# A change to a kernel

A Trainium2 kernel in Tile. Each change is traced through the code before it is run; then its result is given, and at the end why.

## The inputs

From the reference program:

~~~python
D_MODEL = 1024
BATCH = 1
SEQ = 1024
DEPTH = 2
CTX_LEN = 256
GRID_W = 64
N_MIXERS = 4
MLP_HIDDEN = 4 * D_MODEL
N_MOD = 6
NORM_EPS = 1e-6
NEG_INF = -1e30
ATTN_HEADS = 16
ATTN_KV_HEADS = 4
ATTN_GROUP = ATTN_HEADS // ATTN_KV_HEADS
HEAD_DIM = D_MODEL // ATTN_HEADS
WINDOW = 128
ATTN_BLOCK = 128
ROPE_BASE = 10000.0
ROPE_AXIS_DIM = HEAD_DIM // 2
ROPE_FREQS = ROPE_AXIS_DIM // 2
GLA_HEADS = 4
GLA_KEY_DIM = D_MODEL // 2
GLA_VAL_DIM = D_MODEL
GLA_DK = GLA_KEY_DIM // GLA_HEADS
GLA_DV = GLA_VAL_DIM // GLA_HEADS
GLA_GATE_RANK = 16
GLA_TAU = 16.0
SCAN_CHUNK = 64
RWKV_HEAD_SIZE = 64
RWKV_HEADS = D_MODEL // RWKV_HEAD_SIZE
RWKV_DECAY_RANK = 64
RWKV_AAA_RANK = 64
RWKV_GATE_RANK = 128
RWKV_LN_EPS = 64e-5
L2_EPS = 1e-12
HGRN_EXPAND = 128
HGRN_HEADS = D_MODEL // HGRN_EXPAND
HGRN_FORGET_DIM = HGRN_HEADS * HGRN_EXPAND
HGRN_IN_DIM = D_MODEL // HGRN_HEADS
N_ATTN_LAYERS = (DEPTH + 3) // N_MIXERS
N_GLA_LAYERS = (DEPTH + 2) // N_MIXERS
~~~

The reference program's inputs, by name, type and shape:

~~~text
x: float32 [1, 1024, 1024]
c: float32 [1, 1024]
ctx: float32 [1, 256, 1024]
c_ctx: float32 [1024]
w_mod: float32 [2, 1024, 6144]
b_mod: float32 [2, 6144]
g_pre_mix: float32 [2, 1024]
g_post_mix: float32 [2, 1024]
g_pre_mlp: float32 [2, 1024]
g_post_mlp: float32 [2, 1024]
w_mlp_in: float32 [2, 1024, 4096]
w_mlp_out: float32 [2, 4096, 1024]
attn_w_qkv: float32 [1, 1024, 1536]
attn_w_o: float32 [1, 1024, 1024]
attn_sink: float32 [1, 16]
gla_w_in: float32 [1, 1024, 3072]
gla_w_gate_down: float32 [1, 2, 1024, 16]
gla_w_gate_up: float32 [1, 2, 16, 512]
gla_gate_bias: float32 [1, 2, 512]
gla_g_norm: float32 [1, 256]
gla_w_o: float32 [1, 1024, 1024]
rwkv_mix: float32 [0, 6, 1024]
rwkv_w_rkv: float32 [0, 3, 1024, 1024]
rwkv_w0: float32 [0, 2, 1024]
rwkv_w_down: float32 [0, 2, 1024, 64]
rwkv_w_up: float32 [0, 2, 64, 1024]
rwkv_a0: float32 [0, 2, 1024]
rwkv_a_down: float32 [0, 2, 1024, 64]
rwkv_a_up: float32 [0, 2, 64, 1024]
rwkv_g_down: float32 [0, 1024, 128]
rwkv_g_up: float32 [0, 128, 1024]
rwkv_k_k: float32 [0, 1024]
rwkv_k_a: float32 [0, 1024]
rwkv_r_k: float32 [0, 16, 64]
rwkv_ln_w: float32 [0, 1024]
rwkv_ln_b: float32 [0, 1024]
rwkv_w_o: float32 [0, 1024, 1024]
hgrn_w_in: float32 [0, 1024, 3072]
hgrn_w_f: float32 [0, 2, 1024, 1024]
hgrn_lb: float32 [2, 1024]
hgrn_g_norm: float32 [0, 128]
hgrn_w_o: float32 [0, 1024, 1024]
~~~

## The kernel

This version passes the check below. Parts that the changes do not touch are left out, as marked.

~~~python
import math
from contextlib import ExitStack
import numpy as np
import concourse.bass as bass
import concourse.tile as tile
from concourse import mybir
from concourse.masks import make_identity
F32 = mybir.dt.float32
F32R = mybir.dt.float32r
AF = mybir.ActivationFunctionType
ALU = mybir.AluOpType
PSUM = bass.MemoryType.PSUM
DRAM = bass.MemoryType.DRAM
P = 128
D = 1024
KT = D // P
SEQ = 1024
CTX = 256
NC_T = CTX // P
NL_T = SEQ // P
NT = NC_T + NL_T
HID = 4096
HEADS = 16
KVH = 4
HD = 64
GRID_W = 64
EPS = 1e-6
BIG = 1e30
GH = 4
DK = 128
DV = 256
RANK = 16
TAU = 16.0
SLOTS = 46
class Acts:
    def __init__(self, kb, groups):
        self.kb, self.groups = kb, groups
        self.at = {i: (g, n) for g, grp in enumerate(groups) for n, i in enumerate(grp)}
        self.slots = [None] * len(groups)
    def alloc(self, g):
        if self.slots[g] is None:
            w = P * len(self.groups[g])
            per = 1024 // w
            self.slots[g] = [
                [self.kb.u((P, per, w), F32R, f"a{part}") for _ in range(KT // per)] for part in "hl"
            ]
        return self.slots[g]
    def pieces(self, i):
        g, n = self.at[i]
        sl = self.alloc(g)
        per = KT // len(sl[0])
        ts = slice(P * n, P * (n + 1))
        return [(per * j, per * (j + 1), sl[0][j][:, :, ts], sl[1][j][:, :, ts]) for j in range(len(sl[0]))]
    def group(self, g, k):
        sl = self.slots[g]
        per = KT // len(sl[0])
        return tuple(sl[part][k // per][:, k % per, :] for part in range(2))
    def tile(self, i, k):
        g, n = self.at[i]
        return tuple(a[:, P * n : P * (n + 1)] for a in self.group(g, k))
class Backbone:
    def __init__(self, es, tc, t, out):
        self.tc, self.nc, self.t, self.out = tc, tc.nc, t, out
        self.n = 0
        self.cp = es.enter_context(tc.tile_pool(name="cp", bufs=1))
        self.sm = es.enter_context(tc.tile_pool(name="sm", bufs=4))
        self.up = es.enter_context(tc.tile_pool(name="up", bufs=SLOTS))
        self.hp = es.enter_context(tc.tile_pool(name="hp", bufs=4))
        self.pp = es.enter_context(tc.tile_pool(name="pp", bufs=1, space=PSUM))
        self.dp = es.enter_context(tc.tile_pool(name="dp", bufs=1, space=DRAM))
    def nm(self, s):
        self.n += 1
        return f"{s}_{self.n}"
    def u(self, shape=(P, 1024), dt=F32, s="u"):
        free = int(np.prod(shape[1:]))
        tl = self.up.tile([P, 1024], dt, tag="u", name=self.nm(s))
        if len(shape) == 3:
            return tl[:, :free].rearrange("p (a b) -> p a b", a=shape[1])
        return tl[:, :free]
    def half(self, s="h", dt=F32):
        return self.hp.tile([P, 512], dt, tag="half", name=self.nm(s))
    def small(self, w, s="sm"):
        return self.sm.tile([P, w], F32, tag=f"s{w}", name=self.nm(s), bufs=8)
    def const(self, shape, s, dt=F32, tag=None):
        return self.cp.tile(list(shape), dt, tag=tag or s, name=s)
    def ps2(self, s="s"):
        return self.pp.tile([P, 1024], F32, tag="s", name=self.nm(s), bufs=2)
    def ps1(self, s="b"):
        return self.pp.tile([P, 512], F32, tag="b", name=self.nm(s), bufs=4)
    def split(self, src, hi, lo):
        self.nc.scalar.copy(hi, src)
        self.nc.vector.tensor_tensor(lo, src, hi.bitcast(F32), op=ALU.subtract)
    def weight(self, srcs, s="w"):
        raw = self.u(s=s + "r")
        for sl, ap in srcs:
            dst = raw[sl] if not callable(sl) else sl(raw)
            self.nc.sync.dma_start(dst, ap)
        hi, lo = self.u(dt=F32R, s=s + "h"), self.u(dt=F32R, s=s + "l")
        self.split(raw, hi, lo)
        return hi, lo
    def mm3(self, out, a, b, start, stop):
        mm = self.nc.tensor.matmul
        mm(out, a[0], b[0], start=start, stop=False)
        mm(out, a[0], b[1], start=False, stop=False)
        mm(out, a[1], b[0], start=False, stop=stop)
    def rstd(self, ss, w, inv_n):
        nc = self.nc
        r = self.small(w, "rs")
        nc.gpsimd.tensor_scalar(r, ss, inv_n, EPS, ALU.mult, ALU.add)
        nc.gpsimd.tensor_tensor(r, r, self.mhalf[:, :w], op=ALU.pow)
        return r
    def consts(self):
        nc, t = self.nc, self.t
        self.ident = self.const([P, P], "ident")
        make_identity(nc, self.ident)
        self.mhalf = self.const([P, 4], "mhalf")
        nc.gpsimd.memset(self.mhalf, -0.5)
        rows = self.half("rows")[:40, :P]
        nc.sync.dma_start(rows[0:16, :], t["g_pre_mix"].rearrange("l (k p) -> (l k) p", p=P))
        nc.sync.dma_start(rows[16:32, :], t["g_pre_mlp"].rearrange("l (k p) -> (l k) p", p=P))
        nc.sync.dma_start(rows[32:40, :], t["gla_gate_bias"].rearrange("o d (k p) -> (o d k) p", p=P))
        crow = self.half("crow")[:16, :P]
        nc.sync.dma_start(crow[0:8, :], t["c"].rearrange("o (k p) -> (o k) p", p=P))
        nc.sync.dma_start(crow[8:16, :], t["c_ctx"].rearrange("(k p) -> k p", p=P))
        nc.scalar.activation(crow, crow, AF.Silu)
        pc = self.ps1()
        nc.tensor.transpose(pc[:, 0:16], crow, self.ident[:16, :16])
        nc.tensor.transpose(pc[:, 16:56], rows, self.ident[:40, :40])
        self.cT = self.const([P, KT, 32], "cT")
        nc.gpsimd.memset(self.cT, 0.0)
        nc.vector.tensor_copy(self.cT[:, :, 0:2], pc[:, 0:16].rearrange("p (s k) -> p k s", s=2))
        self.cols = self.const([P, 40], "cols")
        nc.vector.tensor_copy(self.cols, pc[:, 16:56])
    def mod_start(self, l, g):
        nc, t = self.nc, self.t
        st = {"l": l, "g": g, "k": 0, "ps": self.ps1("mod")}
        return st
    def mod_step(self, st):
        nc = self.nc
        k, g, l = st["k"], st["g"], st["l"]
        wm = []
        for h in range(2):
            raw = self.u(s="wm")
            c0 = 2048 * g + 1024 * h
            nc.sync.dma_start(raw, self.t["w_mod"][l, P * k : P * (k + 1), c0 : c0 + 1024])
            wm.append(raw)
        for j in range(4):
            nc.tensor.matmul(
                st["ps"][32 * j : 32 * (j + 1), :],
                self.cT[:, k, :],
                wm[j // 2][:, 512 * (j % 2) : 512 * (j % 2 + 1)],
                start=(k == 0),
                stop=(k == KT - 1),
                tile_position=(0, 32 * j),
            )
        st["k"] += 1
        if st["k"] == KT:
            self.mod_end(st)
    def mod_end(self, st):
        nc, t = self.nc, self.t
        l, g = st["l"], st["g"]
        rows = self.half("brow")
# ... lines 163 to 168 left out
        nc.vector.tensor_add(m, st["ps"], rows)
# ... lines 170 to 189 left out
    def modcols(self, l, which, shift, scale):
        nc = self.nc
        G = self.const([P, 2, KT], f"G{l}{which}")
        S = self.const([P, 2, KT], f"S{l}{which}")
# ... lines 194 to 199 left out
        return G, S
    def gate_rows(self, l, which, s):
        nc = self.nc
        gm = self.gm[l, 1 + which]
        row = self.u(s="grow")
        for j in range(2):
            r = 32 * (2 * which + j) + s
            pb = self.ps1("grow")
            nc.tensor.matmul(pb, self.ident[:, r : r + 1].to_broadcast([P, P]), gm, start=True, stop=True)
            nc.scalar.copy(row[:, 512 * j : 512 * (j + 1)], pb)
        return row
    def pre_norm(self, x, l, which, s, dst):
        nc = self.nc
        G, S = self.pre[l, which]
        xn = self.u(s="xn")
        ss = self.small(1, "ss")
        nc.scalar.activation(xn, x, AF.Square, accum_out=ss)
        r = self.rstd(ss, 1, 1.0 / D)
        nc.vector.tensor_scalar(xn, x, r, None, ALU.mult)
        h = self.u((P, KT, P), s="h")
        for q in range(2):
            pt = self.ps1("xt")
            for k in range(4):
                kk = 4 * q + k
                nc.tensor.transpose(pt[:, P * k : P * (k + 1)], xn[:, P * kk : P * (kk + 1)], self.ident)
            for k in range(4):
                kk = 4 * q + k
                src = pt[:, P * k : P * (k + 1)]
                sc, sh = G[:, s, kk : kk + 1], S[:, s, kk : kk + 1]
                if k % 2 == 0:
                    nc.scalar.activation(h[:, kk, :], src, AF.Identity, scale=sc, bias=sh)
                else:
                    nc.vector.tensor_scalar(h[:, kk, :], src, sc, sh, ALU.mult, ALU.add)
        for k0, k1, hi, lo in dst:
            self.split(h[:, k0:k1, :], hi, lo)
    def post_norm(self, y, x, grow):
        nc = self.nc
        o = self.u(s="xo")
        ss = self.small(1, "ss")
        nc.scalar.activation(o, y, AF.Square, accum_out=ss)
        r = self.rstd(ss, 1, 1.0 / D)
        nc.vector.scalar_tensor_tensor(o, y, r, grow, ALU.mult, ALU.mult)
        nc.gpsimd.tensor_tensor(o, o, x, op=ALU.add)
        return o
    def x_in(self, i):
        t = self.t
        x = self.u(s="x")
        src = t["ctx"][0, P * i : P * (i + 1), :] if i < NC_T else t["x"][0, P * (i - NC_T) : P * (i - NC_T + 1), :]
        self.nc.sync.dma_start(x, src)
        return x
    def attn_consts(self):
        nc, t = self.nc, self.t
        self.rope = self.const([P, 2, NL_T, 32], "rope")
# ... lines 253 to 255 left out
        self.nsink = self.const([P, HEADS], "nsink")
        nc.vector.tensor_scalar(self.nsink, sk, -1.0, None, ALU.mult)
        self.mask = self.const([P, 768], "mask")
# ... lines 259 to 269 left out
        q, kv = [], []
# ... lines 271 to 278 left out
    def qkv_tile(self, i, h, wq, wkv):
        nc = self.nc
        pq, pkv = self.ps2("q"), self.ps1("kv")
        for k in range(KT):
            a = h.tile(i, k)
            for n in range(2):
                sl = slice(512 * n, 512 * (n + 1))
                self.mm3(pq[:, sl], a, (wq[k][0][:, sl], wq[k][1][:, sl]), k == 0, k == KT - 1)
            self.mm3(pkv, a, wkv[k], k == 0, k == KT - 1)
        q = self.u(s="q")
        for p in range(2):
            nc.scalar.activation(
                q[:, 512 * p : 512 * (p + 1)].rearrange("p (i b d) -> p i b d", i=4, b=2),
                pq[:, 512 * p : 512 * (p + 1)].rearrange("p (b i d) -> p i b d", b=2, i=4),
                AF.Copy,
                scale=-(HD**-0.5),
            )
        kv = self.half("k")
        nc.scalar.copy(kv, pkv)
        v = self.v[i // 4][:, i % 4, :]
        nc.gpsimd.tensor_copy(v, kv[:, 256:512])
        k_ = kv[:, 0:256]
        if i >= NC_T:
            q, k_ = self.rotate(q, 16, i - NC_T), self.rotate(k_, 4, i - NC_T)
        qT = self.u((P, 8, P), s="qT")
        for g in range(2):
            pt = self.ps1("qt")
            for c in range(4):
                cc = 4 * g + c
                nc.tensor.transpose(pt[:, P * c : P * (c + 1)], q[:, P * cc : P * (cc + 1)], self.ident)
            dst = qT[:, 4 * g : 4 * (g + 1), :]
            src = pt.rearrange("p (a b) -> p a b", a=4)
            if g == 0:
                nc.vector.tensor_copy(dst, src)
            else:
                nc.scalar.copy(dst, src)
        self.qT[i] = qT
        pt = self.ps1("kt")
        for p in range(2):
            nc.tensor.transpose(pt[:, P * p : P * (p + 1)], k_[:, P * p : P * (p + 1)], self.ident)
        for p in range(2):
            nc.vector.tensor_copy(self.kslice(p, i, 1), pt[:, P * p : P * (p + 1)])
    def kslice(self, p, i, n):
        if i < NC_T:
            return self.kTc[:, p, P * i : P * (i + n)]
        return self.kTl[p][:, P * (i - NC_T) : P * (i - NC_T + n)]
    def rotate(self, x, nh, b):
        nc = self.nc
        o = self.u(s="rot") if nh == 16 else self.half("rk")[:, :256]
        w = 32 * nh
        t1 = self.half("t1")[:, :w]
        t2 = self.half("t2")[:, :w]
        def half(ap, i):
            v = ap.rearrange("p (g two f) -> p g two f", two=2, f=16)[:, :, i, :]
            return v.rearrange("p (h a) f -> p h a f", a=2)
        def tab(c):
            v = self.rope[:, c, b, :].rearrange("p (a f) -> p a f", a=2)
            return v.unsqueeze(1).to_broadcast([P, nh, 2, 16])
        def tmp(tt):
            return tt.rearrange("p (h a f) -> p h a f", a=2, f=16)
        x1, x2 = half(x, 0), half(x, 1)
        nc.vector.tensor_tensor(tmp(t1), x1, tab(0), op=ALU.mult)
        nc.vector.tensor_tensor(tmp(t2), x2, tab(1), op=ALU.mult)
        nc.vector.tensor_tensor(half(o, 0), tmp(t1), tmp(t2), op=ALU.subtract)
        t3 = self.half("t3")[:, :w]
        t4 = self.half("t4")[:, :w]
        nc.gpsimd.tensor_tensor(tmp(t3), x2, tab(0), op=ALU.mult)
        nc.gpsimd.tensor_tensor(tmp(t4), x1, tab(1), op=ALU.mult)
        nc.gpsimd.tensor_tensor(half(o, 1), tmp(t3), tmp(t4), op=ALU.add)
        return o
    def attend(self, i):
        nc = self.nc
        qT = self.qT[i]
        lat = i >= NC_T
        b = i - NC_T
        k0, k1 = (max(b - 1, 0), min(b + 2, NL_T)) if lat else (0, 0)
        nloc = P * (k1 - k0)
        off = 512 - nloc
        w = nloc + CTX
        if not lat:
            mask = self.mask[:, 384:640]
        elif b == NL_T - 1:
            mask = self.mask.rearrange("p (a k) -> p a k", a=2)[:, :, 0:256]
        else:
            mask = self.mask[:, 384 - nloc : 640]
        ktiles = [NC_T + k for k in range(k0, k1)] + list(range(NC_T))
        oT = self.u((P, 8, P), s="oT")
        for p in range(2):
            probs = [[None] * 4 for _ in range(2)]
            nm, sums = self.small(8, "nm"), self.small(8, "sum")
            for i4 in range(4):
                ps = [self.ps2("sc") for _ in range(2)]
                for part in range(2):
                    for e in range(2):
                        m = (part + e) % 2
                        rows = slice(64 * e, 64 * (e + 1))
                        om = slice(64 * m, 64 * (m + 1))
                        lhsT = qT[rows, 4 * p + i4, om]
                        if lat:
                            nc.tensor.matmul(
                                ps[e][om, off:512], lhsT, self.kTl[p][rows, P * k0 : P * k1], start=True, stop=True
                            )
                    for e in range(2):
                        m = (part + e) % 2
                        rows = slice(64 * e, 64 * (e + 1))
                        om = slice(64 * m, 64 * (m + 1))
                        lhsT = qT[rows, 4 * p + i4, om]
                        nc.tensor.matmul(ps[e][om, 512:768], lhsT, self.kTc[rows, p, :], start=True, stop=True)
                for e in range(2):
                    head = (2 * p + e) * 4 + i4
                    c = 4 * e + i4
                    pr = self.u(s="pr")[:, :w]
                    def like(ap):
                        return ap if len(mask.shape) == 2 else ap.rearrange("p (a k) -> p a k", a=2)
                    nc.vector.tensor_tensor_reduce(
                        out=like(pr), in0=like(ps[e][:, off:768]), in1=mask, scale=1.0,
                        scalar=self.nsink[:, head : head + 1],
                        op0=ALU.add, op1=ALU.min, accum_out=nm[:, c : c + 1],
                    )
                    nc.scalar.activation(
                        pr, pr, AF.Exp, bias=nm[:, c : c + 1], scale=-1.0, accum_out=sums[:, c : c + 1]
                    )
                    probs[e][i4] = pr
            den = self.small(8, "den")
            nc.vector.tensor_sub(den, nm, self.nsink[:, 8 * p : 8 * (p + 1)])
            nc.scalar.activation(den, den, AF.Exp)
            nc.vector.tensor_add(den, den, sums)
            nc.vector.reciprocal(den, den)
            for e in range(2):
                for i4 in range(4):
                    c = 4 * e + i4
                    pr = probs[e][i4]
                    nc.gpsimd.tensor_scalar(pr, pr, den[:, c : c + 1], None, ALU.mult)
            po = self.ps1("o")
            nk = len(ktiles)
            for kt, tile_i in enumerate(ktiles):
                pT = self.u((P, 2, 512), s="pT")
                for e in range(2):
                    pt = self.ps1("pt")
                    for i4 in range(4):
                        nc.tensor.transpose(
                            pt[:, P * i4 : P * (i4 + 1)], probs[e][i4][:, P * kt : P * (kt + 1)], self.ident
                        )
                    if e == 0:
                        nc.vector.tensor_copy(pT[:, e, :], pt)
                    else:
                        nc.scalar.copy(pT[:, e, :], pt)
                for e in range(2):
                    g = 2 * p + e
                    nc.tensor.matmul(
                        po[64 * e : 64 * (e + 1), :],
                        self.v[tile_i // 4][:, tile_i % 4, HD * g : HD * (g + 1)],
                        pT[:, e, :],
                        start=(kt == 0),
                        stop=(kt == nk - 1),
                    )
            nc.scalar.copy(oT[:, 4 * p : 4 * (p + 1), :], po.rearrange("p (a b) -> p a b", a=4))
        self.oT[i] = oT
    def o_weights_attn(self):
        w = self.t["attn_w_o"][0].rearrange("(p b i d) n -> p i b d n", p=2, b=2, i=4)
        res = []
        for p in range(2):
            for i4 in range(4):
                srcs = [(slice(64 * e, 64 * (e + 1)), w[p, i4, e]) for e in range(2)]
                res.append(self.weight(srcs, "wo"))
        return res
    def out_proj(self, o, wo):
        py = self.ps2("y")
        for n in range(2):
            sl = slice(512 * n, 512 * (n + 1))
            for k in range(KT):
                self.mm3(py[:, sl], (o[0][:, k, :], o[1][:, k, :]), (wo[k][0][:, sl], wo[k][1][:, sl]), k == 0, k == KT - 1)
        return py
# ... lines 452 to 456 left out
        def load_in(n):
            c0 = P * n
            src = w_in[:, c0 : c0 + P].rearrange("(k p) n -> p k n", p=P)
            return self.weight([(lambda r: r.rearrange("p (k n) -> p k n", k=KT), src)], "wi")
        def load_out(n):
            return self.weight([(slice(None), w_out[P * n : P * (n + 1), :])], "wu")
        acc = {}
        nxt = load_in(0)
# ... lines 465 to 504 left out
    def gla_consts(self):
# ... lines 506 to 515 left out
        self.after = self.const([P, P], "after", mybir.dt.int32)
# ... lines 517 to 523 left out
        self.fac = [self.const([P, 2, NT], f"fac{h}") for h in range(GH)]
        self.ogd = [self.dp.tile([P, D], F32, name=f"ogd{i}") for i in range(NL_T)]
# ... lines 526 to 535 left out
    def gla_head_weights(self, c0):
        src = self.t["gla_w_in"][0][:, c0 : c0 + P].rearrange("(k p) n -> p k n", p=P)
        hi, lo = self.weight([(lambda r: r.rearrange("p (k n) -> p k n", k=KT), src)], "wh")
        return [(hi[:, P * k : P * (k + 1)], lo[:, P * k : P * (k + 1)]) for k in range(KT)]
    def rows_proj(self, h, i, w):
        pv = self.ps1("rp")
        for k in range(KT):
            self.mm3(pv, h.tile(i, k), w[k], k == 0, k == KT - 1)
        return pv
    def gla_v(self, h, i, w, hp):
        if i % 2 == 0:
            self.gv[hp, i // 2] = self.u((P, 2, 512), s="gv")
        self.nc.scalar.copy(self.gv[hp, i // 2][:, i % 2, :], self.rows_proj(h, i, w))
    def gla_og(self, h, i, w, n):
        nc = self.nc
        og = self.half("og")
        nc.scalar.activation(og, self.rows_proj(h, i, w), AF.Silu)
        og3 = og.rearrange("p (a v) -> p a v", a=2)
        nc.gpsimd.tensor_tensor(og3, og3, self.gnorm.unsqueeze(1).to_broadcast([P, 2, DV]), op=ALU.mult)
        nc.sync.dma_start(self.ogd[i - NC_T][:, 512 * n : 512 * (n + 1)], og)
    def gla_down(self, h):
        nc, t = self.nc, self.t
        raw = self.u((P, KT, P), s="gd")
        nc.gpsimd.memset(raw, 0.0)
        for d in range(2):
            src = t["gla_w_gate_down"][0, d].rearrange("(k p) r -> p k r", p=P)
            for o in (0, 32):
                nc.sync.dma_start(raw[:, :, o + RANK * d : o + RANK * (d + 1)], src)
# ... lines 564 to 587 left out
    def chunks(g):
        return slice(0, 2) if g == 0 else slice(4 * g - 2, 4 * g + 2)
    def gla_gates(self, head, g):
        nc = self.nc
        w = CTX if g == 0 else 512
# ... lines 593 to 626 left out
        return res
    def gla_head(self, h, head, wk, wq):
        nc = self.nc
        if head % 2 == 0:
# ... lines 631 to 654 left out
        mid, tot, fac = self.mid[head], self.tot[head], self.fac[head]
# ... lines 656 to 663 left out
        nc.scalar.activation(fac, fac, AF.Exp, scale=1.0 / TAU)
    def kchunk(self, head, d, i):
        if i < NC_T:
            return self.gkc[head // 2][:, 2 * (head % 2) + d, P * i : P * (i + 1)]
        return self.lat_chunk(self.gk[head], d, i)
    @staticmethod
    def lat_chunk(pair, d, i):
        g, n = divmod(i - NC_T, 4)
        return pair[g][:, d, P * n : P * (n + 1)]
    def gla_update(self, hp, d, i):
        nc = self.nc
        pt = self.ps1("kT")
        for e in range(2):
            nc.tensor.transpose(pt[:, P * e : P * (e + 1)], self.kchunk(2 * hp + e, d, i), self.ident)
        kt = self.half("kt")[:, : 2 * P]
        nc.scalar.copy(kt, pt[:, : 2 * P])
        pu = self.ps1("U")
        v = self.gv[hp, i // 2][:, i % 2, :]
        for e in range(2):
            sl = slice(DV * e, DV * (e + 1))
            nc.tensor.matmul(pu[:, sl], kt[:, P * e : P * (e + 1)], v[:, sl], start=True, stop=True)
        return pu
    def gla_step(self, hp, d, prev, i, q, r):
        for e in range(2):
            sl = slice(DV * e, DV * (e + 1))
            fac = self.fac[2 * hp + e][:, d, prev : prev + 1]
            self.nc.gpsimd.tensor_scalar(r[:, sl], q[:, sl], fac, None, ALU.mult)
    def gla_add(self, hp, d, i, r):
        pu = self.gla_update(hp, d, i)
        q = self.half("Q")
        if r is None:
            self.nc.vector.tensor_copy(q, pu)
        else:
            self.nc.vector.tensor_add(q, r, pu)
        return q
    def gla_backward(self, hp):
        order = list(reversed(range(NC_T))) + list(reversed(range(NC_T, NT)))
        states, q = {}, None
        for n, i in enumerate(order):
            r = None
            if n:
                if i < NC_T:
                    r = self.half("Rb")
                else:
                    if (i - NC_T) % 2 == 1:
                        pair = self.u((P, 2, 512), s="Rb")
                    r = pair[:, (i - NC_T) % 2, :]
                    states[i] = r
                self.gla_step(hp, 1, order[n - 1], i, q, r)
            if n < NT - 1:
                q = self.gla_add(hp, 1, i, r)
        return states
    def gla_forward(self, hp, back, done):
        nc = self.nc
        q = None
        for i in range(NT):
            r = None
            if i:
                r = self.half("Rf")
                self.gla_step(hp, 0, i - 1, i, q, r)
            if i >= NC_T:
                pa = self.ps1("A")
                pa4 = pa.rearrange("p (e d t) -> p e d t", e=2, d=2)
                for e in range(2):
                    head = 2 * hp + e
                    for d in range(2):
                        nc.tensor.matmul(
                            pa4[:, e, d, :], self.kchunk(head, d, i), self.lat_chunk(self.gq[head], d, i), start=True, stop=True
                        )
                am = self.half("Am")[:, : 2 * P].rearrange("p (e t) -> p e t", e=2)
                nc.vector.tensor_tensor(
                    am, pa4[:, :, 1, :], self.twice.unsqueeze(1).to_broadcast([P, 2, P]), op=ALU.mult
                )
                nc.vector.copy_predicated(
                    am, self.after.unsqueeze(1).to_broadcast([P, 2, P]), pa4[:, :, 0, :]
                )
                po = self.ps1("oo")
                v = self.gv[hp, i // 2][:, i % 2, :]
                for e in range(2):
                    head = 2 * hp + e
                    sl = slice(DV * e, DV * (e + 1))
                    nc.tensor.matmul(po[:, sl], self.lat_chunk(self.gq[head], 1, i), back[i][:, sl], start=True, stop=False)
                    nc.tensor.matmul(po[:, sl], am[:, e, :], v[:, sl], start=False, stop=False)
                    nc.tensor.matmul(po[:, sl], self.lat_chunk(self.gq[head], 0, i), r[:, sl], start=False, stop=True)
                done(i, po)
            if i < NT - 1:
                q = self.gla_add(hp, 0, i, r)
    def gla_out(self, i, o0, o1):
        nc = self.nc
        sg = self.u(s="sg")
        nc.sync.dma_start(sg, self.ogd[i - NC_T])
        on = self.u(s="on")
        ss = self.small(4, "ss4")
        for hd in range(GH):
            src = (o0, o1)[hd // 2][:, DV * (hd % 2) : DV * (hd % 2 + 1)]
            sl = slice(DV * hd, DV * (hd + 1))
            nc.scalar.activation(on[:, sl], src, AF.Square, accum_out=ss[:, hd : hd + 1])
        r = self.rstd(ss, 4, 1.0 / DV)
        for hd in range(GH):
            src = (o0, o1)[hd // 2][:, DV * (hd % 2) : DV * (hd % 2 + 1)]
            sl = slice(DV * hd, DV * (hd + 1))
            nc.vector.scalar_tensor_tensor(on[:, sl], src, r[:, hd : hd + 1], sg[:, sl], ALU.mult, ALU.mult)
        hi, lo = self.u((P, KT, P), F32R, "oh"), self.u((P, KT, P), F32R, "ol")
        for g in range(2):
            pt = self.ps1("oT")
            for k in range(4):
                kk = 4 * g + k
                nc.tensor.transpose(pt[:, P * k : P * (k + 1)], on[:, P * kk : P * (kk + 1)], self.ident)
            sl = slice(4 * g, 4 * (g + 1))
            self.split(pt.rearrange("p (a b) -> p a b", a=4), hi[:, sl, :], lo[:, sl, :])
        return hi, lo
    def stream(self, i):
        return 1 if i < NC_T else 0
    def run(self):
        nc, t = self.nc, self.t
        self.mt, self.gm, self.pre = {}, {}, {}
        self.qT, self.oT = {}, {}
        self.consts()
        st = self.mod_start(0, 0)
        for _ in range(KT):
# ... lines 784 to 786 left out
        self.attn_consts()
        xs = [self.x_in(0), self.x_in(1)]
        wq, wkv = self.qkv_weights()
        self.kTc = self.u((P, 2, CTX), s="kTc")
        self.kTl = [self.u(s="kTl") for _ in range(2)]
        self.v = [self.u((P, 4, 256), s="v") for _ in range(3)]
        st = self.mod_start(0, 1)
        for i in range(NT):
            x = xs.pop(0)
            h = Acts(self, [[i]])
            self.pre_norm(x, 0, 0, self.stream(i), h.pieces(i))
            if i + 2 < NT:
                xs.append(self.x_in(i + 2))
            self.qkv_tile(i, h, wq, wkv)
            if i >= 2:
                self.mod_step(st)
        st = self.mod_start(0, 2)
        for i in range(NT):
            self.attend(i)
            if i < KT:
                self.mod_step(st)
        wo = self.o_weights_attn()
        rows = [self.gate_rows(0, 0, s) for s in range(2)]
        x1d = [self.dp.tile([P, D], F32, name=f"x1d{i}") for i in range(NT)]
        h1 = Acts(self, groups)
        for i in range(NT):
            x = self.x_in(i)
            hi, lo = self.u((P, KT, P), F32R, "oh"), self.u((P, KT, P), F32R, "ol")
            self.split(self.oT[i], hi, lo)
            y = self.out_proj((hi, lo), wo)
            x1 = self.post_norm(y, x, rows[self.stream(i)])
            nc.sync.dma_start(x1d[i], x1)
            self.pre_norm(x1, 0, 1, self.stream(i), h1.pieces(i))
        mods = []
        def mod_next():
            if not mods or mods[-1]["k"] == KT:
                mods.append(self.mod_start(1, len(mods)))
            self.mod_step(mods[-1])
        first = {}
        def gla_first():
            first["rows"] = [self.gate_rows(0, 1, s) for s in range(2)]
            first["wv"] = self.gla_col_weights(1024)
        hooks = [[mod_next] * (2 if b < 9 else 1) for b in range(15)] + [[gla_first]]
        x2d = [self.dp.tile([P, D], F32, name=f"x2d{i}") for i in range(NL_T)]
# ... lines 831 to 841 left out
        lat = range(NC_T, NT)
# ... lines 843 to 847 left out
        o0 = {}
        def keep(i, po):
            if (i - NC_T) % 2 == 0:
                o0["pair"] = self.u((P, 2, 512), s="o0")
            o0[i] = o0["pair"][:, (i - NC_T) % 2, :]
            nc.scalar.copy(o0[i], po)
        for head in range(2):
            self.gla_head(h2, head, self.gla_head_weights(P * 4 + P * head), self.gla_head_weights(P * head))
        back = self.gla_backward(0)
        self.gla_forward(0, back, keep)
        wv = self.gla_col_weights(1536)
        for i in range(NT):
            self.gla_v(h2, i, wv, 1)
        for head in range(2, 4):
            self.gla_head(h2, head, self.gla_head_weights(P * 4 + P * head), self.gla_head_weights(P * head))
        back = self.gla_backward(1)
        w = t["gla_w_o"][0]
        wo = [self.weight([(slice(None), w[P * k : P * (k + 1), :])], "wo") for k in range(KT)]
        row = self.gate_rows(1, 0, 0)
        x3d = [self.dp.tile([P, D], F32, name=f"x3d{i}") for i in range(NL_T)]
        h3 = Acts(self, lat_groups)
        def close(i, po):
            oT = self.gla_out(i, o0[i], po)
            y = self.out_proj(oT, wo)
            x = self.u(s="x2")
            nc.sync.dma_start(x, x2d[i - NC_T])
            x3 = self.post_norm(y, x, row)
            nc.sync.dma_start(x3d[i - NC_T], x3)
            self.pre_norm(x3, 1, 1, 0, h3.pieces(i))
        self.gla_forward(1, back, close)
        last = {}
        def last_rows():
            last["row"] = self.gate_rows(1, 1, 0)
        def finish1(i, y):
            x = self.u(s="x3")
            nc.sync.dma_start(x, x3d[i - NC_T])
            x4 = self.post_norm(y, x, last["row"])
            nc.sync.dma_start(self.out[0, P * (i - NC_T) : P * (i - NC_T + 1), :], x4)
        self.mlp(1, h3, [[] for _ in range(15)] + [[last_rows]], finish1)
def backbone(tc, t, out):
    with ExitStack() as es:
        Backbone(es, tc, t, out).run()
def rope_tables():
    f = np.arange(16, dtype=np.float32)
    inv = np.float32(10000.0) ** (-f * np.float32(2.0) / np.float32(32.0))
    pos = np.arange(SEQ)
    row, col = (pos // GRID_W).astype(np.float32), (pos % GRID_W).astype(np.float32)
    ang = np.concatenate([row[:, None] * inv, col[:, None] * inv], axis=1).astype(np.float32)
    return np.stack([np.cos(ang), np.sin(ang)]).astype(np.float32)
_INS = [
# ... lines 898 to 901 left out
def kernel(**inputs):
# ... lines 903 to 907 left out
    t = {
        n[3:]: nc.dram_tensor(n, a.shape, mybir.dt.from_np(a.dtype), kind="ExternalInput").ap()
        for n, a in arrays.items()
    }
    out = nc.dram_tensor("out_0", (1, SEQ, D), F32, kind="ExternalOutput").ap()
# ... lines 913 to 917 left out
~~~

## The check

Each version is built for the chip and then run in the instruction-level simulator with its race detector on. The run must end, and the outputs must be finite and agree with the reference within bounds. A version can fail by a data race, a semaphore race, a deadlock, NaN or inf, wrong values, a read of memory that it has not written, or a refusal by the build. The simulator fills memory that was never written with NaN and refuses most reads of bytes that still belong to an earlier tile. Tile gives a tile its slot at its first write; tiles of one tag take their slots in the order in which the code first writes them, while other ready work may be reordered; a deadlock over slots is found when the kernel is built. The race detector takes semaphore waits and drains, with what follows from them, as order. Queue order serves between TensorE's matmuls and transposes, except in the row-tile case below; on another engine it does not order a compute instruction's write after an earlier compute instruction's read, whatever the distance. It also counts as data races, when nothing orders them, two engines on one PSUM bank and 32-partition quadrant, reads included; two matmuls from different row tiles of one tiling mode into one bank and quadrant; and two Pool instructions in which different Q7 cores both read or both write the same 16 partitions, the cores being counted from each operand's start partition. A wait on an engine's compute instruction covers its earlier compute instructions. Most reads of SBUF or PSUM bytes last written under another tensor's name are refused, padding included.

## Change 1, to the kernel above

~~~diff
--- before.py
+++ after.py
@@ -122,7 +122,12 @@
         crow = self.half("crow")[:16, :P]
         nc.sync.dma_start(crow[0:8, :], t["c"].rearrange("o (k p) -> (o k) p", p=P))
         nc.sync.dma_start(crow[8:16, :], t["c_ctx"].rearrange("(k p) -> k p", p=P))
-        nc.scalar.activation(crow, crow, AF.Silu)
+        nc.scalar.preload_act_table_set("natural_log_exp_and_others")
+        sg = self.half("sg")[:16, :P]
+        nc.scalar.activation(sg, crow, AF.Exp, scale=-1.0)
+        nc.vector.tensor_scalar(sg, sg, 1.0, None, ALU.add)
+        nc.vector.reciprocal(sg, sg)
+        nc.vector.tensor_mul(crow, crow, sg)
         pc = self.ps1()
         nc.tensor.transpose(pc[:, 0:16], crow, self.ident[:16, :16])
         nc.tensor.transpose(pc[:, 16:56], rows, self.ident[:40, :40])
@@ -208,30 +213,33 @@
             nc.tensor.matmul(pb, self.ident[:, r : r + 1].to_broadcast([P, P]), gm, start=True, stop=True)
             nc.scalar.copy(row[:, 512 * j : 512 * (j + 1)], pb)
         return row
-    def pre_norm(self, x, l, which, s, dst):
+    def pre_norm(self, x, l, which, s, dst, inplace=False):
         nc = self.nc
         G, S = self.pre[l, which]
-        xn = self.u(s="xn")
+        xn = x if inplace else self.u(s="xn")
         ss = self.small(1, "ss")
-        nc.scalar.activation(xn, x, AF.Square, accum_out=ss)
+        junk = dst[0][2] if inplace else xn.rearrange("p (a b) -> p a b", a=KT)
+        nc.scalar.activation(junk, x.rearrange("p (a b) -> p a b", a=KT), AF.Square, accum_out=ss)
         r = self.rstd(ss, 1, 1.0 / D)
         nc.vector.tensor_scalar(xn, x, r, None, ALU.mult)
-        h = self.u((P, KT, P), s="h")
         for q in range(2):
             pt = self.ps1("xt")
             for k in range(4):
                 kk = 4 * q + k
                 nc.tensor.transpose(pt[:, P * k : P * (k + 1)], xn[:, P * kk : P * (kk + 1)], self.ident)
+            h = self.half("h").rearrange("p (k t) -> p k t", k=4)
             for k in range(4):
                 kk = 4 * q + k
                 src = pt[:, P * k : P * (k + 1)]
                 sc, sh = G[:, s, kk : kk + 1], S[:, s, kk : kk + 1]
                 if k % 2 == 0:
-                    nc.scalar.activation(h[:, kk, :], src, AF.Identity, scale=sc, bias=sh)
+                    nc.scalar.activation(h[:, k, :], src, AF.Identity, scale=sc, bias=sh)
                 else:
-                    nc.vector.tensor_scalar(h[:, kk, :], src, sc, sh, ALU.mult, ALU.add)
-        for k0, k1, hi, lo in dst:
-            self.split(h[:, k0:k1, :], hi, lo)
+                    nc.vector.tensor_scalar(h[:, k, :], src, sc, sh, ALU.mult, ALU.add)
+            for k0, k1, hi, lo in dst:
+                a, b = max(k0, 4 * q), min(k1, 4 * q + 4)
+                if a < b:
+                    self.split(h[:, a - 4 * q : b - 4 * q, :], hi[:, a - k0 : b - k0, :], lo[:, a - k0 : b - k0, :])
     def post_norm(self, y, x, grow):
         nc = self.nc
         o = self.u(s="xo")
@@ -293,13 +301,12 @@
                 AF.Copy,
                 scale=-(HD**-0.5),
             )
-        kv = self.half("k")
-        nc.scalar.copy(kv, pkv)
-        v = self.v[i // 4][:, i % 4, :]
-        nc.gpsimd.tensor_copy(v, kv[:, 256:512])
-        k_ = kv[:, 0:256]
+        k_ = self.half("k")[:, 0:256]
+        nc.scalar.copy(k_, pkv[:, 0:256])
+        nc.scalar.copy(self.v[i // 4][:, i % 4, :], pkv[:, 256:512])
         if i >= NC_T:
-            q, k_ = self.rotate(q, 16, i - NC_T), self.rotate(k_, 4, i - NC_T)
+            self.rotate(q, 16, i - NC_T)
+            self.rotate(k_, 4, i - NC_T)
         qT = self.u((P, 8, P), s="qT")
         for g in range(2):
             pt = self.ps1("qt")
@@ -324,7 +331,6 @@
         return self.kTl[p][:, P * (i - NC_T) : P * (i - NC_T + n)]
     def rotate(self, x, nh, b):
         nc = self.nc
-        o = self.u(s="rot") if nh == 16 else self.half("rk")[:, :256]
         w = 32 * nh
         t1 = self.half("t1")[:, :w]
         t2 = self.half("t2")[:, :w]
@@ -339,101 +345,126 @@
         x1, x2 = half(x, 0), half(x, 1)
         nc.vector.tensor_tensor(tmp(t1), x1, tab(0), op=ALU.mult)
         nc.vector.tensor_tensor(tmp(t2), x2, tab(1), op=ALU.mult)
-        nc.vector.tensor_tensor(half(o, 0), tmp(t1), tmp(t2), op=ALU.subtract)
         t3 = self.half("t3")[:, :w]
         t4 = self.half("t4")[:, :w]
         nc.gpsimd.tensor_tensor(tmp(t3), x2, tab(0), op=ALU.mult)
         nc.gpsimd.tensor_tensor(tmp(t4), x1, tab(1), op=ALU.mult)
-        nc.gpsimd.tensor_tensor(half(o, 1), tmp(t3), tmp(t4), op=ALU.add)
-        return o
-    def attend(self, i):
-        nc = self.nc
-        qT = self.qT[i]
-        lat = i >= NC_T
+        nc.vector.tensor_tensor(x1, tmp(t1), tmp(t2), op=ALU.subtract)
+        nc.gpsimd.tensor_tensor(x2, tmp(t3), tmp(t4), op=ALU.add)
+    def block(self, i):
+        if i < NC_T:
+            return 0, 0, CTX, self.mask[:, 384:640], list(range(NC_T))
         b = i - NC_T
-        k0, k1 = (max(b - 1, 0), min(b + 2, NL_T)) if lat else (0, 0)
+        k0, k1 = max(b - 1, 0), min(b + 2, NL_T)
         nloc = P * (k1 - k0)
-        off = 512 - nloc
-        w = nloc + CTX
-        if not lat:
-            mask = self.mask[:, 384:640]
-        elif b == NL_T - 1:
+        if b == NL_T - 1:
             mask = self.mask.rearrange("p (a k) -> p a k", a=2)[:, :, 0:256]
         else:
             mask = self.mask[:, 384 - nloc : 640]
-        ktiles = [NC_T + k for k in range(k0, k1)] + list(range(NC_T))
-        oT = self.u((P, 8, P), s="oT")
-        for p in range(2):
-            probs = [[None] * 4 for _ in range(2)]
-            nm, sums = self.small(8, "nm"), self.small(8, "sum")
+        return k0, k1, nloc + CTX, mask, [NC_T + k for k in range(k0, k1)] + list(range(NC_T))
+    def scores(self, st, i4):
+        nc = self.nc
+        i, p = st["i"], st["p"]
+        qT = self.qT[i]
+        k0, k1, w, mask, _ = self.block(i)
+        off = 768 - w
+        ps = [self.ps2("sc") for _ in range(2)]
+        for lat in (True, False):
+            if lat and k0 == k1:
+                continue
+            for part in range(2):
+                for e in range(2):
+                    m = (part + e) % 2
+                    rows = slice(64 * e, 64 * (e + 1))
+                    om = slice(64 * m, 64 * (m + 1))
+                    lhsT = qT[rows, 4 * p + i4, om]
+                    if lat:
+                        nc.tensor.matmul(
+                            ps[e][om, off:512], lhsT, self.kTl[p][rows, P * k0 : P * k1], start=True, stop=True
+                        )
+                    else:
+                        nc.tensor.matmul(ps[e][om, 512:768], lhsT, self.kTc[rows, p, :], start=True, stop=True)
+        def like(ap):
+            return ap if len(mask.shape) == 2 else ap.rearrange("p (a k) -> p a k", a=2)
+        for e in range(2):
+            head = (2 * p + e) * 4 + i4
+            c = 4 * e + i4
+            pr = self.u(s="pr")[:, :w]
+            nc.vector.tensor_tensor_reduce(
+                out=like(pr), in0=like(ps[e][:, off:768]), in1=mask, scale=1.0,
+                scalar=self.nsink[:, head : head + 1],
+                op0=ALU.add, op1=ALU.min, accum_out=st["nm"][:, c : c + 1],
+            )
+            nc.scalar.activation(
+                pr, pr, AF.Exp, bias=st["nm"][:, c : c + 1], scale=-1.0, accum_out=st["sums"][:, c : c + 1]
+            )
+            st["probs"][e][i4] = pr
+    def softmax(self, st):
+        nc = self.nc
+        p, nm = st["p"], st["nm"]
+        den = self.small(8, "den")
+        nc.vector.tensor_sub(den, nm, self.nsink[:, 8 * p : 8 * (p + 1)])
+        nc.scalar.activation(den, den, AF.Exp)
+        nc.vector.tensor_add(den, den, st["sums"])
+        nc.vector.reciprocal(den, den)
+        for i4 in range(4):
+            for e in range(2):
+                c = 4 * e + i4
+                pr = st["probs"][e][i4]
+                nc.gpsimd.tensor_scalar(pr, pr, den[:, c : c + 1], 0.0, ALU.mult, ALU.add)
+    def values(self, st, kt):
+        nc = self.nc
+        i, p = st["i"], st["p"]
+        ktiles = self.block(i)[4]
+        if kt >= len(ktiles):
+            return
+        if kt == 0:
+            st["po"] = self.ps1("o")
+        po, tile_i = st["po"], ktiles[kt]
+        pT = self.u((P, 2, 512), s="pT")
+        for e in range(2):
+            pt = self.ps1("pt")
             for i4 in range(4):
-                ps = [self.ps2("sc") for _ in range(2)]
-                for part in range(2):
-                    for e in range(2):
-                        m = (part + e) % 2
-                        rows = slice(64 * e, 64 * (e + 1))
-                        om = slice(64 * m, 64 * (m + 1))
-                        lhsT = qT[rows, 4 * p + i4, om]
-                        if lat:
-                            nc.tensor.matmul(
-                                ps[e][om, off:512], lhsT, self.kTl[p][rows, P * k0 : P * k1], start=True, stop=True
-                            )
-                    for e in range(2):
-                        m = (part + e) % 2
-                        rows = slice(64 * e, 64 * (e + 1))
-                        om = slice(64 * m, 64 * (m + 1))
-                        lhsT = qT[rows, 4 * p + i4, om]
-                        nc.tensor.matmul(ps[e][om, 512:768], lhsT, self.kTc[rows, p, :], start=True, stop=True)
-                for e in range(2):
-                    head = (2 * p + e) * 4 + i4
-                    c = 4 * e + i4
-                    pr = self.u(s="pr")[:, :w]
-                    def like(ap):
-                        return ap if len(mask.shape) == 2 else ap.rearrange("p (a k) -> p a k", a=2)
-                    nc.vector.tensor_tensor_reduce(
-                        out=like(pr), in0=like(ps[e][:, off:768]), in1=mask, scale=1.0,
-                        scalar=self.nsink[:, head : head + 1],
-                        op0=ALU.add, op1=ALU.min, accum_out=nm[:, c : c + 1],
-                    )
-                    nc.scalar.activation(
-                        pr, pr, AF.Exp, bias=nm[:, c : c + 1], scale=-1.0, accum_out=sums[:, c : c + 1]
-                    )
-                    probs[e][i4] = pr
-            den = self.small(8, "den")
-            nc.vector.tensor_sub(den, nm, self.nsink[:, 8 * p : 8 * (p + 1)])
-            nc.scalar.activation(den, den, AF.Exp)
-            nc.vector.tensor_add(den, den, sums)
-            nc.vector.reciprocal(den, den)
-            for e in range(2):
+                nc.tensor.transpose(
+                    pt[:, P * i4 : P * (i4 + 1)], st["probs"][e][i4][:, P * kt : P * (kt + 1)], self.ident
+                )
+            if e == 0:
+                nc.vector.tensor_copy(pT[:, e, :], pt)
+            else:
+                nc.scalar.copy(pT[:, e, :], pt)
+        for e in range(2):
+            g = 2 * p + e
+            nc.tensor.matmul(
+                po[64 * e : 64 * (e + 1), :],
+                self.v[tile_i // 4][:, tile_i % 4, HD * g : HD * (g + 1)],
+                pT[:, e, :],
+                start=(kt == 0),
+                stop=(kt == len(ktiles) - 1),
+            )
+        if kt == len(ktiles) - 1:
+            if p == 0:
+                self.oT[i] = self.u((P, 8, P), s="oT")
+            nc.scalar.copy(self.oT[i][:, 4 * p : 4 * (p + 1), :], po.rearrange("p (a b) -> p a b", a=4))
+    def attention(self, steps):
+        before = None
+        for i in range(NT):
+            for p in range(2):
+                st = {
+                    "i": i, "p": p, "probs": [[None] * 4 for _ in range(2)],
+                    "nm": self.small(8, "nm"), "sums": self.small(8, "sum"),
+                }
                 for i4 in range(4):
-                    c = 4 * e + i4
-                    pr = probs[e][i4]
-                    nc.gpsimd.tensor_scalar(pr, pr, den[:, c : c + 1], None, ALU.mult)
-            po = self.ps1("o")
-            nk = len(ktiles)
-            for kt, tile_i in enumerate(ktiles):
-                pT = self.u((P, 2, 512), s="pT")
-                for e in range(2):
-                    pt = self.ps1("pt")
-                    for i4 in range(4):
-                        nc.tensor.transpose(
-                            pt[:, P * i4 : P * (i4 + 1)], probs[e][i4][:, P * kt : P * (kt + 1)], self.ident
-                        )
-                    if e == 0:
-                        nc.vector.tensor_copy(pT[:, e, :], pt)
-                    else:
-                        nc.scalar.copy(pT[:, e, :], pt)
-                for e in range(2):
-                    g = 2 * p + e
-                    nc.tensor.matmul(
-                        po[64 * e : 64 * (e + 1), :],
-                        self.v[tile_i // 4][:, tile_i % 4, HD * g : HD * (g + 1)],
-                        pT[:, e, :],
-                        start=(kt == 0),
-                        stop=(kt == nk - 1),
-                    )
-            nc.scalar.copy(oT[:, 4 * p : 4 * (p + 1), :], po.rearrange("p (a b) -> p a b", a=4))
-        self.oT[i] = oT
+                    self.scores(st, i4)
+                    if before:
+                        self.values(before, i4)
+                if before:
+                    self.values(before, 4)
+                self.softmax(st)
+                before = st
+            if steps:
+                steps.pop(0)()
+        for kt in range(5):
+            self.values(before, kt)
     def o_weights_attn(self):
         w = self.t["attn_w_o"][0].rearrange("(p b i d) n -> p i b d n", p=2, b=2, i=4)
         res = []
@@ -548,8 +579,11 @@
         self.nc.scalar.copy(self.gv[hp, i // 2][:, i % 2, :], self.rows_proj(h, i, w))
     def gla_og(self, h, i, w, n):
         nc = self.nc
-        og = self.half("og")
-        nc.scalar.activation(og, self.rows_proj(h, i, w), AF.Silu)
+        og, px = self.half("og"), self.rows_proj(h, i, w)
+        nc.scalar.activation(og, px, AF.Exp, scale=-1.0)
+        nc.gpsimd.tensor_scalar(og, og, 1.0, 1.0, ALU.mult, ALU.add)
+        nc.vector.reciprocal(og, og)
+        nc.vector.tensor_tensor(og, og, px, op=ALU.mult)
         og3 = og.rearrange("p (a v) -> p a v", a=2)
         nc.gpsimd.tensor_tensor(og3, og3, self.gnorm.unsqueeze(1).to_broadcast([P, 2, DV]), op=ALU.mult)
         nc.sync.dma_start(self.ogd[i - NC_T][:, 512 * n : 512 * (n + 1)], og)
@@ -687,7 +721,7 @@
         for e in range(2):
             sl = slice(DV * e, DV * (e + 1))
             fac = self.fac[2 * hp + e][:, d, prev : prev + 1]
-            self.nc.gpsimd.tensor_scalar(r[:, sl], q[:, sl], fac, None, ALU.mult)
+            self.nc.gpsimd.tensor_scalar(r[:, sl], q[:, sl], fac, 0.0, ALU.mult, ALU.add)
     def gla_add(self, hp, d, i, r):
         pu = self.gla_update(hp, d, i)
         q = self.half("Q")
@@ -763,12 +797,14 @@
             src = (o0, o1)[hd // 2][:, DV * (hd % 2) : DV * (hd % 2 + 1)]
             sl = slice(DV * hd, DV * (hd + 1))
             nc.vector.scalar_tensor_tensor(on[:, sl], src, r[:, hd : hd + 1], sg[:, sl], ALU.mult, ALU.mult)
+        return on
+    def turn(self, on):
         hi, lo = self.u((P, KT, P), F32R, "oh"), self.u((P, KT, P), F32R, "ol")
         for g in range(2):
             pt = self.ps1("oT")
             for k in range(4):
                 kk = 4 * g + k
-                nc.tensor.transpose(pt[:, P * k : P * (k + 1)], on[:, P * kk : P * (kk + 1)], self.ident)
+                self.nc.tensor.transpose(pt[:, P * k : P * (k + 1)], on[:, P * kk : P * (kk + 1)], self.ident)
             sl = slice(4 * g, 4 * (g + 1))
             self.split(pt.rearrange("p (a b) -> p a b", a=4), hi[:, sl, :], lo[:, sl, :])
         return hi, lo
@@ -791,32 +827,41 @@
         self.kTl = [self.u(s="kTl") for _ in range(2)]
         self.v = [self.u((P, 4, 256), s="v") for _ in range(3)]
         st = self.mod_start(0, 1)
-        for i in range(NT):
-            x = xs.pop(0)
+        def pre(i):
             h = Acts(self, [[i]])
-            self.pre_norm(x, 0, 0, self.stream(i), h.pieces(i))
+            self.pre_norm(xs.pop(0), 0, 0, self.stream(i), h.pieces(i), inplace=True)
             if i + 2 < NT:
                 xs.append(self.x_in(i + 2))
+            return h
+        h = pre(0)
+        for i in range(NT):
+            nxt = pre(i + 1) if i + 1 < NT else None
             self.qkv_tile(i, h, wq, wkv)
+            h = nxt
             if i >= 2:
                 self.mod_step(st)
         st = self.mod_start(0, 2)
-        for i in range(NT):
-            self.attend(i)
-            if i < KT:
-                self.mod_step(st)
+        self.attention([lambda: self.mod_step(st)] * KT)
         wo = self.o_weights_attn()
         rows = [self.gate_rows(0, 0, s) for s in range(2)]
         x1d = [self.dp.tile([P, D], F32, name=f"x1d{i}") for i in range(NT)]
         h1 = Acts(self, groups)
-        for i in range(NT):
-            x = self.x_in(i)
+        def mixed(i, o, nxt, wo, x, row, xd, h, l):
+            n = nxt()
+            y = self.out_proj(o, wo)
+            x1 = self.post_norm(y, x, row)
+            nc.sync.dma_start(xd, x1)
+            self.pre_norm(x1, l, 1, self.stream(i), h.pieces(i))
+            return n
+        def parts(i):
+            if i >= NT:
+                return None
             hi, lo = self.u((P, KT, P), F32R, "oh"), self.u((P, KT, P), F32R, "ol")
             self.split(self.oT[i], hi, lo)
-            y = self.out_proj((hi, lo), wo)
-            x1 = self.post_norm(y, x, rows[self.stream(i)])
-            nc.sync.dma_start(x1d[i], x1)
-            self.pre_norm(x1, 0, 1, self.stream(i), h1.pieces(i))
+            return hi, lo
+        o = parts(0)
+        for i in range(NT):
+            o = mixed(i, o, lambda: parts(i + 1), wo, self.x_in(i), rows[self.stream(i)], x1d[i], h1, 0)
         mods = []
         def mod_next():
             if not mods or mods[-1]["k"] == KT:
@@ -861,20 +906,20 @@
         for head in range(2, 4):
             self.gla_head(h2, head, self.gla_head_weights(P * 4 + P * head), self.gla_head_weights(P * head))
         back = self.gla_backward(1)
+        on = {}
+        def close(i, po):
+            on[i] = self.gla_out(i, o0[i], po)
+        self.gla_forward(1, back, close)
         w = t["gla_w_o"][0]
         wo = [self.weight([(slice(None), w[P * k : P * (k + 1), :])], "wo") for k in range(KT)]
         row = self.gate_rows(1, 0, 0)
         x3d = [self.dp.tile([P, D], F32, name=f"x3d{i}") for i in range(NL_T)]
         h3 = Acts(self, lat_groups)
-        def close(i, po):
-            oT = self.gla_out(i, o0[i], po)
-            y = self.out_proj(oT, wo)
+        o = self.turn(on[NC_T])
+        for i in lat:
             x = self.u(s="x2")
             nc.sync.dma_start(x, x2d[i - NC_T])
-            x3 = self.post_norm(y, x, row)
-            nc.sync.dma_start(x3d[i - NC_T], x3)
-            self.pre_norm(x3, 1, 1, 0, h3.pieces(i))
-        self.gla_forward(1, back, close)
+            o = mixed(i, o, lambda: self.turn(on[i + 1]) if i + 1 < NT else None, wo, x, row, x3d[i - NC_T], h3, 1)
         last = {}
         def last_rows():
             last["row"] = self.gate_rows(1, 1, 0)
~~~

### Trace

1. The hunks in order.
 - `consts`: Silu becomes Exp, add, reciprocal, multiply; new half tile `sg`; a table preload.
 - `pre_norm`: `inplace` option; Square output goes to `dst[0][2]` or `xn`; `h` becomes one half tile per q, with split pieces re-indexed.
 - `qkv_tile`: `k_` is a half tile, V is copied from PSUM by ScalarE, both rotations are in place.
 - `rotate`: no output tile; the subtract moves after the t3 and t4 products.
 - `attend` becomes `block`, `scores`, `softmax`, `values`, `attention`, software pipelined over (i, p); tags u, s, b, s8.
 - `gla_og`: Silu from Exp, with `px` held in PSUM. `gla_step`: second op adds 0.0.
 - `gla_out` is split, giving `turn`.
 - `run`: `pre` one tile ahead, `mixed`, `parts`, and `close` that only stores `on[i]`, with the projection moved after `gla_forward`.

2. `consts`. Half tiles are `rows`, `crow`, `sg`: three of the four slots of tag "half". `sg` is first written by the Exp over partitions 0-15 and 128 columns, and all readers use that slice. crow * 1/(1+exp(-crow)) is Silu. All operands start at partition 0. `natural_log_exp_and_others` contains exp by the Trainium skill's ScalarE activation page, and Exp is the function asked for. This closes.

3. `pre_norm` indices. For `Acts(self, [[i]])`, w = 128, per = 8, so `pieces` gives one piece (0, 8, hi, lo) shaped [128, 8, 128]. The Square writes hi as junk with the matching 8 x 128 shape. q=0: a=0, b=4, h[:,0:4], hi[:,0:4]. q=1: a=4, b=8, h[:,0:4], hi[:,4:8]. For a group of four tiles, w = 512, per = 2, pieces (0,2),(2,4),(4,6),(6,8): q=1 skips the first two and takes h[:,0:2] and h[:,2:4]. Indices agree. The junk in hi is overwritten by the split, a write after write on one tracked tile. With `inplace`, Square reads x before `tensor_scalar` rewrites it, same-index elementwise. Values are right.

4. `qkv_tile`. `k_` is first written by `nc.scalar.copy(k_, pkv[:, 0:256])`, on columns 0-255, and nothing reads columns 256-511. V is written by ScalarE from `pkv[:, 256:512]`, fp32 to SBUF, legal. For i = 0 and 1 no rotation runs, so `k_` is released after its two transposes.

5. `rotate`, arithmetic. t1 = x1 cos, t2 = x2 sin, t3 = x2 cos, t4 = x1 sin, then x1 = t1 - t2 and x2 = t3 + t4. Both old halves are consumed before either is overwritten, so the result is right if the instructions can all run.

6. `rotate`, slots. Do the temporaries fit tag "half"? The pool is `tile_pool(name="hp", bufs=4)` and `half` passes no other count, so four slots. Trip i = 2 is the first with `i >= NC_T`.
 - `k_` is written first, before `self.rotate(q, 16, 0)`: slot 1. Its last readers are the "kt" transposes, after `self.rotate(k_, 4, 0)`.
 - w = 32*16 = 512. t1 is written by the first VectorE product: slot 2. t2: slot 3.
 - t3 is first written by `nc.gpsimd.tensor_tensor(tmp(t3), x2, tab(0), ...)`: slot 4.
 - t4 is first written by `nc.gpsimd.tensor_tensor(tmp(t4), x1, tab(1), ...)`: a fifth slot is needed.
 Earlier half tiles (`h` of the `pre` calls for tile 3 and before) do not help: once they are all released the total is still four slots against five live tiles.

7. Can any of the four be released before t4's first write?
 - t1 and t2 have their last reader in `nc.vector.tensor_tensor(x1, tmp(t1), tmp(t2), op=ALU.subtract)`. It writes x1, which the t4 product reads earlier in the code. Tile tracks that write after read, so the subtract follows the t4 product.
 - t3's last reader is the final add, which also reads t4.
 - `k_` is released only after its own rotation and transposes. That rotation makes a further t1 to t4, and tiles of one tag are first written in code order, so they come after the q rotation's t4.
 So the t4 product waits for a slot, and every slot's release waits for the t4 product. That is a cycle.

8. Could reordering avoid it by holding `k_` back? `k_`'s first write precedes t1's in code, and same-tag first writes keep that order, so `k_` holds a slot before t1 gets one. The subtract cannot be pulled forward past the read of x1. No schedule escapes.

9. Contrast with the code before the change. There the output was a separate `o`, and the subtract stood before t3 and t4: kv, t1, t2, then t1 and t2 are releasable as soon as the subtract runs, since it wrote `o` and waited on no t4. t3 and t4 could take those slots. The K rotation had kv, rk, t1, t2 = 4, with t1 and t2 free after the subtract. The count of four slots was sufficient because of exactly the order and the extra tile that the diff removes.

10. The K rotation by itself in the new code: `k_` plus t1, t2, t3, t4 is again five, with the same dependence on x1. A second instance, at the same trip.

11. `scores`. ps[e] is written only from rows 64e, so one row tile per PSUM tile; the two m values lie on different partition halves. Columns `off:512` and 512:768 sit in different banks of the two-bank tile. off = 768 - w equals the former 512 - nloc. No collision.

12. `values` and `attention`. Tag "b" holds `mod` 1, po 1, pt 2 = 4. Tag s8: nm, sum, den for two steps = 6 of 8. probs take 8 u tiles per step, 16 in all; with up to 11 qT/oT, 6 K/V tiles, 2 pT and 2 wm, the total is 37 of 46. The largest ktiles is five, reached by i4 0 to 3 plus kt = 4. The last step is drained by `range(5)`. This closes.

13. `gla_og`: `px` is read by ScalarE then VectorE, in a tracked dependency, and GpSimd touches only `og` and `gnorm`, both in SBUF. `gla_step` adding 0.0 keeps the value.

14. Late part: `on` holds 8 u tiles until `turn`, `o0` 4, and weights follow after `gla_forward`. `qkv_weights`, `gla_head` and part of `run` are left out, so exact u totals are not formed here.

15. Weighing. Nothing printed shows an operand refusal ahead of the scheduling. The slot cycle at i = 2 is certain on every schedule and would be found when the kernel is built, before any value or race could be observed. The forecast is a deadlock on tag "half" at t4's first write in the q rotation.

Verdict before the run: it deadlocks (chance of passing: 3 in 100).

### Result

The version deadlocked.

~~~text
DeadlockException: Deadlock detected!
Tile reset_5868 (needed by I-5869, InstMemset from kernel.py::539) is waiting for a slot of tag 'mask' of pool 'cp' (bufs=1); all of that tag's slots are held by mask_196.
Tile gnorm_5879 (needed by I-5880, InstDMACopy from kernel.py::552) is waiting for a slot of tag 'rope' of pool 'cp' (bufs=1); all of that tag's slots are held by rope_190.
Tile t4_129_704 (needed by I-706, InstTensorTensor from kernel.py::351) is waiting for a slot of tag 'half' of pool 'hp' (bufs=4); all of that tag's slots are held by k_125_696, t1_126_699, t2_127_700, t3_128_703.
If the tiles on a line above must be live at the same time, raise bufs= for their tag or give some of them another tag.
  line 958, in kernel: with tile.TileContext(nc) as tc:
~~~

## Trying a fix

Steps 6 and 7 found this: t4_129_704, needed by I-706, waits for tag 'half' (bufs=4), held by k_125_696, t1_126_699, t2_127_700 and t3_128_703. The t4 product must precede the subtract, but t3's need not, so t3 can wait for t1's slot.

~~~diff
--- before.py
+++ after.py
@@ -348,7 +348,7 @@
         t3 = self.half("t3")[:, :w]
         t4 = self.half("t4")[:, :w]
-        nc.gpsimd.tensor_tensor(tmp(t3), x2, tab(0), op=ALU.mult)
         nc.gpsimd.tensor_tensor(tmp(t4), x1, tab(1), op=ALU.mult)
         nc.vector.tensor_tensor(x1, tmp(t1), tmp(t2), op=ALU.subtract)
+        nc.gpsimd.tensor_tensor(tmp(t3), x2, tab(0), op=ALU.mult)
         nc.gpsimd.tensor_tensor(x2, tmp(t3), tmp(t4), op=ALU.add)
     def block(self, i):
~~~

With k_, t1, t2 and t4 the four slots suffice. The subtract then frees t1 and t2 before t3 is first written, in both rotations. It still overwrites x1 after its last read, and x2 stays intact until t3 has read it, so values hold. No slot or byte is added. The remaining risk is a fault hidden behind the deadlock, such as the total of tag "u" in the late part, where lines are left out. Chance of passing: 82 in 100.

The patched version passed the check.

The pass confirms that ordering the t4 product, the subtract and the t3 product lets both rotations live within `bufs=4`, and that no fault the check can see lay behind the deadlock; the patched version was not run on a chip. The patch cures the fault and keeps the in-place rotation. It gives up the freedom of the t3 product to run before the subtract. A fifth slot in `hp` does not fit in SBUF beside `SLOTS = 46`; with one slot of tag "u" given up for it, it would be another place to mend.

## Why change 1 failed

The rule is stated under "The check": a tile takes its slot at its first write, and first writes of one tag follow code order, so a tile that waits must not be needed by every release it waits for. The kernel before the change was protected by its separate output `o`: the subtract stood ahead of t3 and t4, overwrote nothing they read, and so freed two slots.

On a chip. The build stops while the instructions are being ordered, so no program exists and nothing reaches a chip.

The trace in hindsight. The trace found the real cause. Steps 6 and 7 decided it, by counting the live tiles and tracing each possible release back to the t4 product; step 8 rightly ruled out an escape by reordering, and step 9 gives what protected the old code. The second instance in step 10, the K rotation, was not reached by the failing build; the patched version reorders the same lines for it, and it fits in four slots. The pass supports the closures of steps 2, 3, 11, 12 and 13, whose code it keeps, though not each count in them. It also shows that the space left open in step 14 suffices with `SLOTS = 46`. Step 14 rested on left-out lines and said so.

To carry over. When a change makes an operation in place, moves a reader that frees a tile, or keeps more tiles live, recount the live tiles of that tag at each first write, callers' tiles included. Where a first write must wait for a slot, check that at least one of the releases it can wait for does not itself depend on that write.
